# A change to a kernel

A Trainium2 kernel in Tile for eight cores. Each change is traced through the code before it is run; then its result is given, and at the end why.

## The inputs

From the reference program:

~~~python
D_MODEL = 1024
BATCH = 1
SEQ = 512
DEPTH = 1
PLE_DIM = 256
ATTN_WIDTH = D_MODEL // 2
CONV_WIDTH = D_MODEL - ATTN_WIDTH
ATTN_HEAD_DIM = 64
N_ATTN_HEADS = ATTN_WIDTH // (2 * ATTN_HEAD_DIM)
ATTN_V_DIM = 2 * ATTN_HEAD_DIM
QK_COLS = N_ATTN_HEADS * 2 * ATTN_HEAD_DIM
V_COLS = N_ATTN_HEADS * ATTN_V_DIM
IN_COLS = 2 * QK_COLS + V_COLS + 2 * CONV_WIDTH
CONV_KERNEL = 31
ROPE_THETA = 10000.0
Q_BLOCK = 128
N_PEER_HEADS = 8
N_KEYS = 128
N_EXPERTS = N_KEYS * N_KEYS
PEER_TOPK = 16
PEER_QUERY_DIM = 256
PEER_HALF = PEER_QUERY_DIM // 2
PEER_CHUNK = 128
EPS = 1e-6
kernel_name = "hymba_conv_diffattn_peer_ple"
_drawn_inputs = setup_float32
def setup_float32(seed: int = 0) -> dict:
    key = jax.random.key(0)
    ks = jax.random.split(key, 24)
    f32 = jnp.float32
    nrm = lambda k, shape, s: jax.random.normal(k, shape, f32) * s
    gain = lambda k, shape: 1.0 + 0.02 * jax.random.normal(k, shape, f32)
    L, D = DEPTH, D_MODEL
    return {
        "x": nrm(ks[0], (BATCH, SEQ, D), 1.0),
        "p": nrm(ks[1], (DEPTH, BATCH, SEQ, PLE_DIM), 1.0),
        "attn_norm_g": gain(ks[2], (L, D)),
        "w_in": nrm(ks[3], (L, D, IN_COLS), D ** -0.5),
        "lambda_q1": nrm(ks[4], (L, ATTN_HEAD_DIM), 0.1),
        "lambda_k1": nrm(ks[5], (L, ATTN_HEAD_DIM), 0.1),
        "lambda_q2": nrm(ks[6], (L, ATTN_HEAD_DIM), 0.1),
        "lambda_k2": nrm(ks[7], (L, ATTN_HEAD_DIM), 0.1),
        "subln_g": gain(ks[8], (L, ATTN_V_DIM)),
        "conv_w": nrm(ks[9], (L, CONV_KERNEL, CONV_WIDTH), CONV_KERNEL ** -0.5),
        "conv_b": nrm(ks[10], (L, CONV_WIDTH), 0.02),
        "conv_ln_g": gain(ks[11], (L, CONV_WIDTH)),
        "conv_ln_b": nrm(ks[12], (L, CONV_WIDTH), 0.02),
        "w_out": nrm(ks[13], (L, D, D), D ** -0.5),
        "ffn_norm_g": gain(ks[14], (L, D)),
        "peer_wq": nrm(ks[15], (L, D, N_PEER_HEADS * PEER_QUERY_DIM), D ** -0.5),
        "peer_keys": nrm(ks[16], (L, 2, N_KEYS, PEER_HALF), PEER_HALF ** -0.5),
        "peer_u": nrm(ks[17], (L, N_EXPERTS, D), D ** -0.5),
        "peer_v": nrm(ks[18], (L, N_EXPERTS, D), N_PEER_HEADS ** -0.5),
        "ple_norm_g": gain(ks[19], (L, D)),
        "ple_w_gate": nrm(ks[20], (L, D, D), D ** -0.5),
        "ple_w_proj": nrm(ks[21], (L, PLE_DIM, D), PLE_DIM ** -0.5),
        "final_norm_g": gain(ks[22], (D,)),
    }
def setup_float32(seed=0):
    import zlib
    import numpy as np
    out = dict(_drawn_inputs(seed))
    spreads = {}
    factors = {'subln_g': 8.811,
     'conv_ln_g': 10.033,
     'conv_ln_b': 19.228,
     'ffn_norm_g': 7.935,
     'ple_norm_g': 200.0,
     'final_norm_g': 22.378}
    for name, (base, spread) in spreads.items():
        noise = np.random.default_rng([zlib.crc32(name.encode()), seed]).standard_normal(out[name].shape)
        drawn = base * np.exp(spread * noise) if base else spread * noise
        out[name] = __import__('jax').numpy.asarray(drawn.astype(out[name].dtype))
    for name, factor in factors.items():
        out[name] = (out[name] * factor).astype(out[name].dtype)
    return out
def setup_inputs():
    return {k: jnp.asarray(v).astype(jnp.bfloat16) for k, v in setup_float32(0).items()}
~~~

## The kernel

This version passes the check below. Parts that the changes do not touch are left out, as marked.

~~~python
import numpy as np
import ml_dtypes
import concourse.bass as bass
from concourse import mybir
AL = mybir.AluOpType
AF = mybir.ActivationFunctionType
BF = mybir.dt.bfloat16
F32 = mybir.dt.float32
U32 = mybir.dt.uint32
AX = mybir.AxisListType
RG = [list(range(8))]
EIGHT = ("core_a", "core_b", "hbm")
EPS = 1e-6
# ... lines 14 to 22 left out
def _tables():
# ... lines 24 to 30 left out
    perm = np.zeros((128, 128), np.float32)
# ... lines 32 to 37 left out
    ident = np.eye(128, dtype=np.float32)
# ... lines 39 to 41 left out
    cb = np.concatenate([ident, perm, sel.reshape(128, 64), id2, iot, ir], axis=1).astype(bf)
# ... lines 43 to 46 left out
    cf = np.concatenate([pair, ident], axis=1).astype(np.float32)
# ... lines 48 to 68 left out
def kernel(tc, ins, outs):
    nc = tc.nc
    V, S, P, T, Y = nc.vector, nc.scalar, nc.gpsimd, nc.tensor, nc.sync
# ... lines 72 to 75 left out
    cf_d = nc.inline_tensor(cf_n, "t_cf")
# ... lines 77 to 79 left out
    def after(ins_, other):
        tc.add_manual_dep(ins_.ins, other.ins.name,
# ... lines 82 to 91 left out
    def exch(dst, src, pattern, gather=False, **sizes):
        with tc.collective(replica_groups=RG, shared_outs=[dst], sems=1) as cc:
            kw = dict(repeat=pattern) if gather else dict(rearrange=pattern)
            inc = cc.remote_dma_broadcast_einops(dst, src, remote_sem=cc.sems[0], sizes=sizes or None, **kw)
            cc.wait_inc(cc.sems[0], inc, acquire=[dst])
    with tc.sbuf_pool(name="const", bufs=1) as cp, \
# ... lines 98 to 100 left out
        def pmm(name="mm", shape=(128, 512), dt=F32):
            return ps.tile(list(shape), dt, name=name, tag="mm", bufs=3)
        def ptp(shape, dt=BF):
            return ps.tile(list(shape), dt, name="tp", tag="tp", bufs=1)
        def put(shape, dt=BF):
            return ps.tile(list(shape), dt, name="ut", tag="ut", bufs=2)
        def psm(shape, dt=F32, name="sm"):
            return ps.tile(list(shape), dt, name=name, tag="acc", bufs=2)
# ... lines 109 to 112 left out
        h1 = bp.tile([128, 2, 256], F32, name="h1")
        oT = bp.tile([128, 8, 32], BF, name="oT")
# ... lines 115 to 119 left out
        cb = cp.tile([128, 768], BF, name="cb")
        cf = cp.tile([128, 256], F32, name="cf")
        cu = cp.tile([128, 512 + 2 * NC], U32, name="cu")
        ident, perm, sel = cb[:, 0:128], cb[:, 128:256], cb[:, 256:320].rearrange("p (j t) -> p j t", j=2)
# ... lines 124 to 134 left out
        gB = cp.tile([128, 2, 256], BF, name="gB")
        lamv = cp.tile([128, 4, 64], BF, name="lamv")
        slg = cp.tile([128, 128], BF, name="slg")
# ... lines 138 to 141 left out
        cbb = cp.tile([128, 1], BF, name="cbb")
        cbf = cp.tile([128, 1], F32, name="cbf")
        V.memset(mhalf[:], -0.5)
        V.memset(epst[:], EPS)
# ... lines 146 to 148 left out
        def pw(ms, nm):
            rs = cp.tile(list(ms.shape), F32, name="rs" + nm)
            P.tensor_tensor(rs[:], ms, mhalf[: ms.shape[0], : ms.shape[1]], AL.pow)
            return rs
        def rstd_from(ss, scale, nm):
            ms = cp.tile([ss.shape[0], ss.shape[1]], F32, name="ms" + nm)
            V.tensor_scalar(ms[:], ss, scale, EPS, AL.mult, AL.add)
            return pw(ms[:], nm)
        uv = ins["peer_u"][0].rearrange("(a p) f -> p a f", p=128)
        ur = [None] * 16
        def load_u(a, hold=None):
            ur[a] = bp.tile([128, 1024], BF, name="uv%d" % a, tag="uv", bufs=16)
            bulk(ur[a][:], uv[:, a], hold)
        ucount = [0]
        def ugrp(n, eng, deep=False):
# ... lines 164 to 170 stand in the diff
                dst = UT[:, hf * 4:hf * 4 + 4, a * 128:(a + 1) * 128]
                if eng == "S" or (eng == "B" and hf):
                    S.copy(dst, pu[:])
                else:
                    V.tensor_copy(dst, pu[:])
        with tc.sbuf_pool(name="pa", bufs=1) as pa:
            xs = pa.tile([128, 4, 1024], BF, name="xs")
            W = pa.tile([128, 8, 512], BF, name="W")
# ... lines 179 to 182 left out
            xv = ins["x"][0]
            S.dma_start(out=cb[:, 0:256], in_=cb_d[:, 0:256])
            S.dma_start(out=vrow[0:8], in_=ins["attn_norm_g"][0].rearrange("(k p) -> k p", p=128))
            S.activation(junk0[:], mhalf[:], AF.Square)
            pv_ = ptp([128, 8])
            T.transpose(pv_[:], vrow[:], ident[0:8, 0:8])
            warm = psm((128, 256), name="warm")
            def keep_warm(n):
# ... lines 191 to 196 stand in the diff
            for b in range(4):
                off = s_ * 256 + b * 128 if b < 2 else (1 - s_) * 256 + (b - 2) * 128
                Y.dma_start(out=xs[:, b], in_=xv[bass.ds(off, 128), :])
            wv = ins["w_in"][0].rearrange("(k p) c -> p k c", p=128)
            Y.dma_start(out=W[:, :, 128:256], in_=wv[:, :, bass.ds(h_ * 128 + 512, 128)])
            Y.dma_start(out=W[:, :, 0:128], in_=wv[:, :, bass.ds(h_ * 128, 128)])
            Y.dma_start(out=cst[:, :, 0:256], in_=cs_d[:, :, bass.ds(s_ * 256, 256)])
            Y.dma_start(out=cst[:, :, 256:512], in_=cs_d[:, :, bass.ds((1 - s_) * 256, 256)])
            Y.dma_start(out=W[:, :, 448:512], in_=wv[:, :, bass.ds(pid * 64 + 2048, 64)])
            Y.dma_start(out=W[:, :, 384:448], in_=wv[:, :, bass.ds(pid * 64 + 1536, 64)])
            Y.dma_start(out=vrow2[0:15], in_=ins["conv_w"][0].rearrange("k c -> (k c)")[0:1920].rearrange("(k p) -> k p", p=128))
            Y.dma_start(out=vrow2[15:16, 0:64], in_=ins["conv_w"][0, 30:31, :])
            Y.dma_start(out=vrow2[16:20], in_=ins["conv_ln_g"][0].rearrange("(k p) -> k p", p=128))
            Y.dma_start(out=vrow2[20:24], in_=ins["conv_ln_b"][0].rearrange("(k p) -> k p", p=128))
            Y.dma_start(out=cb[:, 256:768], in_=cb_d[:, 256:768])
            Y.dma_start(out=mk[:], in_=mk_d[bass.ds(s_, 1), :, :, :].rearrange("o p b k -> (o p) b k"))
            Y.dma_start(out=W[:, :, 256:384], in_=wv[:, :, bass.ds(h_ * 128 + 1024, 128)])
# ... lines 214 to 227 stand in the diff
                bulk(wo[:, k], wov[:, k])
            kyr = pa.tile([128, 2, 128], BF, name="kyr")
            ss = pa.tile([128, 8], F32, name="ss")
            msx = pa.tile([128, 4], F32, name="msx")
            rsx = pa.tile([128, 4], F32, name="rsx")
            junk = pa.tile([128, 1024], BF, name="junk")
            junk2 = pa.tile([128, 1024], BF, name="junk2")
            aT = pa.tile([128, 8, 512], BF, name="aT")
            pts = {}
            def finish_norm(b, two=False):
                P.tensor_tensor(msx[:, b:b + 1], ss[:, b:b + 1], epst[:], AL.add)
                if two:
                    P.tensor_tensor(msx[:, b:b + 1], msx[:, b:b + 1], ss[:, b + 1:b + 2], AL.add)
                P.tensor_tensor(rsx[:, b:b + 1], msx[:, b:b + 1], mhalf[:, 0:1], AL.pow)
            def scale_x(b):
                V.tensor_scalar(xs[:, b], xs[:, b], rsx[:, b:b + 1], None, AL.mult)
            def transpose_x(b):
                for hk in range(2):
                    if b % 2 == 0:
                        pts[b // 2, hk] = put([128, 4, 256]) if b < 2 else pmm("pt", (128, 4, 256), BF)
# ... lines 248 to 259 left out
            korder = (0, 4, 1, 5, 2, 6, 3, 7)
# ... lines 261 to 282 left out
            zb = pa.tile([128, 768], BF, name="zb")
# ... lines 284 to 286 left out
            vt = pa.tile([128, 4, 128], BF, name="vt")
# ... lines 288 to 291 left out
            pzk = pmm("pz")
            for k in korder:
                T.matmul(pzk[:], W[:, k, 128:256], aT[:, k], start=k == 0, stop=k == 7)
            pzq = psm((128, 256), name="pzq")
            for k in korder:
                T.matmul(pzq[:], W[:, k, 0:128], aT[:, k, 0:256], start=k == 0, stop=k == 7)
            S.copy(zb[:, 256:768], pzk[:])
# ... lines 299 to 325 stand in the diff
                sm = pa.tile([128, 512], F32, name="sm_", bufs=4)
                V.tensor_tensor_reduce(sm[:], tile[:], mk[:, b], 1.0, 3.0e38, AL.add, AL.min, mx[:, i:i + 1])
# ... lines 328 to 346 stand in the diff
                    T.matmul(pvv[:, b], aT[:, k, b * 128:(b + 1) * 128], W[:, k, 256:384], start=k == 0, stop=k == 7)
            v_mm(0)
            v_mm(1)
            pyc = psm((128, 256), name="pyc")
# ... lines 351 to 362 stand in the diff
            rz = pa.tile([128, 4], F32, name="rz")
            def combine(b):
                V.reciprocal(rz[:, 2 * b:2 * b + 2], zz[:, 2 * b:2 * b + 2])
                V.tensor_tensor(rz[:, 2 * b + 1:2 * b + 2], rz[:, 2 * b + 1:2 * b + 2], nlam[:], AL.mult)
                dgp = pa.tile([128, 2, 128], BF, name="dgp", bufs=2)
                for c in range(2):
                    V.tensor_scalar(dgp[:, c], ident, rz[:, 2 * b + c:2 * b + c + 1], None, AL.mult)
                return dgp
            def tr_p(b, dgp, pT):
                for kb in range(4):
                    for c in range(2):
                        T.matmul(pT[:, kb], pes[2 * b + c][:, kb * 128:(kb + 1) * 128], dgp[:, c], start=c == 0, stop=c == 1)
                return pa.tile([128, 4, 128], BF, name="pcT", bufs=2)
            def pv_mm(b, pcT):
                pO = pmm("pO", (128, 128))
                for kb in range(4):
                    T.matmul(pO[:], pcT[:, kb], vt[:, kb], start=kb == 0, stop=kb == 3)
# ... lines 380 to 443 stand in the diff
            yc = pa.tile([128, 4, 64], BF, name="yc")
            V.scalar_tensor_tensor(yc[:], yt[:], 1.0, yz[:], AL.add, AL.mult)
            pk = ptp([128, 256])
            for c in range(2):
# ... lines 448 to 455 stand in the diff
            phs = []
            for b in range(2):
                ph = pmm("ph", (128, 256))
                phs.append(ph)
                for k in range(8):
                    lt = oTv[:, k] if k < 4 else yc[:, k - 4]
                    for dq in range(4):
                        m_ = T.matmul(ph[dq * 32:dq * 32 + 32, :], lt[:, b * 32:b * 32 + 32], wo[:, k, dq * 256:dq * 256 + 256],
                                      start=k == 0, stop=k == 7, tile_position=(0, dq * 32))
# ... lines 465 to 471 stand in the diff
            for b in range(2):
                V.tensor_tensor(h1[:, b], phs[b][:], xo[:, b], AL.add)
# ... lines 474 to 486 stand in the diff
                    S.copy(dst, src)
                else:
                    V.tensor_copy(dst, src)
            with tc.collective(replica_groups=RG, shared_outs=[mT[0][:], mT[1][:]], sems=2) as cc:
                incs = [cc.remote_dma_broadcast_einops(mT[c][:], mTs[c][:], remote_sem=cc.sems[c], repeat="R p q t -> S p R q t") for c in range(2)]
                for c in range(2):
                    cc.wait_inc(cc.sems[c], incs[c], acquire=[mT[c][:]])
            ugrp(8, "B", deep=True)
        with tc.sbuf_pool(name="pb", bufs=1, reuse_waits="tile") as pb:
            wg = bp.tile([128, 8, 1024], BF, name="wg", tag="wog")
            wp = pb.tile([128, 2, 1024], BF, name="wp")
            po = pb.tile([64, 256], BF, name="po")
            mvc = [mT[c][:].rearrange("p r q (j i) -> p q j r i", j=4) for c in range(2)]
            ks = [(c, q, 2 * q + c) for c in range(2) for q in range(4)]
            qT = pb.tile([128, 2, 512], BF, name="qT", tag="yr", bufs=2)
            first = None
            pqs = [pmm("pq"), pmm("pq")]
            for mc in range(2):
                for c in range(2):
                    for i in range(mc * 4, mc * 4 + 4):
                        _, q, k = ks[i]
                        m_ = T.matmul(pqs[c][:].rearrange("p (j r i) -> p j r i", j=4, r=8), wq[:, k, c * 128:(c + 1) * 128], mvc[mc][:, q], start=i == 0, stop=i == 7)
                        first = first or m_
            for c in range(2):
                for hb in range(2):
                    sl = slice(hb * 256, hb * 256 + 256)
                    if c == 0:
                        S.copy(qT[:, c, sl], pqs[c][:, sl])
# ... lines 515 to 522 stand in the diff
                Y.dma_start(out=po[b * 32:b * 32 + 32], in_=ins["p"][0, 0][bass.ds(pid * 32 + b * 256, 32), :])
            bulk(wp[:], ins["ple_w_proj"][0].rearrange("(k p) c -> p k c", p=128))
            for a in range(16):
                t = bp.tile([128, 1024], BF, name="uv%d" % (a + 16), tag="uv", bufs=16)
                bulk(t[:], vv[:, a])
                VV.append(t)
            wgv = ins["ple_w_gate"][0].rearrange("(k p) c -> p k c", p=128)
            for k in range(0, 8, 2):
                bulk(wg[:, k:k + 2], wgv[:, k:k + 2])
            fg = ins["final_norm_g"].rearrange("(o d) -> o d", o=1)
            for dq in range(4):
                Y.dma_start(out=fing[dq * 32:dq * 32 + 32], in_=fg[:, dq * 256:dq * 256 + 256].to_broadcast([32, 256]))
            psc = []
            for b in range(2):
                pscore = pmm("psc", (128, 2, 2, 128))
                for q in range(2):
                    for c in range(2):
                        T.matmul(pscore[:, q, c], qT[:, c, (b * 2 + q) * 128:(b * 2 + q + 1) * 128], kyT[:, c], start=True, stop=True)
                psc.append(pscore)
            sps = []
            for b in range(2):
                sp = pb.tile([128, 2, 2, 128], F32, name="sp", tag="ysd", bufs=2)
                V.scalar_tensor_tensor(sp[:].rearrange("p a c n -> p (a c n)").bitcast(U32), psc[b][:].rearrange("p a c n -> p (a c n)").bitcast(U32),
                                       0xFFFFFF80, cu[:, 0:512], AL.bitwise_and, AL.bitwise_or)
                sps.append(sp)
            gA = pb.tile([128, 16, 512], BF, name="gA")
            def a_tile(e):
                pA = pmm("pA")
# ... lines 551 to 559 stand in the diff
                            V.max(sv[:, q, c, rnd * 8:rnd * 8 + 8], sp[:, q, c])
                    if rnd == 0:
# ... lines 562 to 567 stand in the diff
                o = 0
                for i0, ni, nj in CAND:
                    V.tensor_tensor(cd[:, :, o:o + ni * nj].rearrange("p q (i j) -> p q i j", i=ni),
                                    sv[:, :, 0, i0:i0 + ni, None].to_broadcast([128, 2, ni, nj]),
                                    sv[:, :, 1, None, 0:nj].to_broadcast([128, 2, ni, nj]), AL.add)
                    o += ni * nj
                ef = pb.tile([128, 2, 2, 16], BF, name="ef", bufs=2)
# ... lines 575 to 577 left out
                ct = pb.tile([128, 2, 16], F32, name="ct", bufs=2)
# ... lines 579 to 584 left out
                gd = pb.tile([128, 2, 16], F32, name="gd", bufs=2)
                V.tensor_tensor(gd[:], ct[:], ct[:, :, 0:1].to_broadcast([128, 2, 16]), AL.subtract)
                ge = pb.tile([128, 2, 16], F32, name="ge", bufs=2)
                S.activation(ge[:], gd[:], AF.Exp)
                iu = pb.tile([128, 2, 2, 16], U32, name="iu", bufs=2)
                V.tensor_scalar(iu[:, :, 0], ct[:].bitcast(U32), 4, 15, AL.logical_shift_right, AL.bitwise_and)
# ... lines 591 to 602 stand in the diff
                V.tensor_tensor(val[:, :, 2], ge[:], gz[:, :, None].to_broadcast([128, 2, 16]), AL.mult)
                return val
            def send_ix(val):
                pvl = ptp([48, 2, 128])
# ... lines 607 to 613 stand in the diff
            def onehots(ix, u):
                oh1 = pb.tile([128, 128, 16], BF, name="oh1", tag="oh1", bufs=2)
                oh2 = pb.tile([128, 128, 16], BF, name="oh2", bufs=2)
                ts_ = slice(u * 16, u * 16 + 16)
                V.tensor_tensor(oh1[:], iotE[:], ix[:, 0:1, ts_].to_broadcast([128, 128, 16]), AL.is_equal)
                V.tensor_tensor(oh2[:], iotE[:], ix[:, 1:2, ts_].to_broadcast([128, 128, 16]), AL.is_equal)
                V.tensor_tensor(oh2[:], oh2[:], ix[:, 2:3, ts_].to_broadcast([128, 128, 16]), AL.mult)
                return oh1, oh2
            def g_mm(Gs, u, oh, part):
                oh1, oh2 = oh
                for t0 in range(part * 8, part * 8 + 8, 4):
                    pg = put([128, 4, 128], F32)
                    for t in range(4):
                        T.matmul(pg[:, t], oh2[:, :, t0 + t], oh1[:, :, t0 + t], start=True, stop=True)
                    S.copy(Gs[:, :, u * 16 + t0:u * 16 + t0 + 4].rearrange("p e t -> p t e"), pg[:])
            Gr = []
            def send_g(Gs):
# ... lines 631 to 671 stand in the diff
            pT2 = pb.tile([128, 2, 64], BF, name="pT2")
            S.copy(pT2[:], ppt[:])
            pe_ = pmm("pe_", (128, 2, 256))
            for b in range(2):
                for k in range(2):
# ... lines 677 to 683 stand in the diff
                H = pb.tile([128, 16, 8, 16], BF, name="H", bufs=2)
                for e0 in range(0, 16, 4):
                    V.tensor_tensor(H[:, e0:e0 + 4], gA[:, e0:e0 + 4, j * 128:(j + 1) * 128].rearrange("p e (r i) -> p e r i", r=8),
                                    Gr[b][:, :, e0:e0 + 4, q * 16:(q + 1) * 16].rearrange("p r e i -> p e r i"), AL.mult)
                return H
            ysd, yrr, accs = {}, {}, {}
            def y_mm(j, dh, H, e0=0, e1=16):
                if dh == 0 and e0 == 0:
                    ysd[j] = pb.tile([128, 1024], BF, name="ysd", tag="ysd", bufs=2)
                if e0 == 0:
                    ysd[j, dh] = pmm("pY")
                pY = ysd[j, dh]
                for e in range(e0, e1):
                    T.matmul(pY[:], H[:, e].rearrange("p r i -> p (r i)"), VV[e][:, dh * 512:dh * 512 + 512], start=e == 0, stop=e == 15)
                if e1 == 16:
                    if dh:
                        V.tensor_copy(ysd[j][:, 512:1024], pY[:])
                    else:
                        S.copy(ysd[j][:, 0:512], pY[:])
            def send_y(j):
                yr = pb.tile([128, 1024], BF, name="yr", tag="yr", bufs=2)
                exch(yr[:], ysd[j][:], "R (S i) d -> S (R i) d", S=8, R=8)
                yrr[j] = yr
            def reduce_y(j):
                b, q = divmod(j, 2)
                if q == 0:
                    accs[b] = psm((128, 256), name="acc")
                for dq in range(4):
# ... lines 712 to 731 stand in the diff
                S.copy(nT[:].rearrange("p (q c) t -> p c q t", c=2), pnt[:].rearrange("p c (q t) -> p c q t", q=4))
                r2 = rstd_from(pn[:], 1.0 / 1024, "p%d" % b)
                V.tensor_scalar(r2[:], r2[:], 0.5, None, AL.mult)
                V.tensor_tensor(h2[:], h2[:], eh[:, b], AL.add)
                fb[b] = (h2, nT, jk, r2)
            def fin3(b):
                h2, nT, jk, r2 = fb[b]
                pgt = psm((128, 256), name="pgt")
                for k in range(8):
                    for dq in range(4):
                        T.matmul(pgt[dq * 32:dq * 32 + 32, :], nT[:, k], wg[:, k, dq * 256:dq * 256 + 256],
                                 start=k == 0, stop=k == 7, tile_position=(0, dq * 32))
                tg = pb.tile([128, 256], F32, name="tg", bufs=2)
                S.activation(tg[:], pgt[:], AF.Tanh, scale=r2[:])
                h3 = pb.tile([128, 256], F32, name="h3", bufs=2)
                V.tensor_tensor(h3[:], tg[:], eh[:, b], AL.mult)
                V.tensor_tensor(h3[:], h3[:], h2[:], AL.add)
                s3 = pb.tile([128, 1], F32, name="s3", bufs=2)
                S.activation(jk[:], h3[:], AF.Square, accum_out=s3[:])
                fb[b] = (h3, s3)
            def fin4(b):
                h3, s3 = fb[b]
                pn = psm((128, 1), name="pn")
                T.matmul(pn[:], pair, s3[:], start=True, stop=True)
                r3 = rstd_from(pn[:], 1.0 / 1024, "f%d" % b)
                of = pb.tile([128, 256], BF, name="of", bufs=2)
                V.scalar_tensor_tensor(of[:], h3[:], r3[:], fing[:], AL.mult, AL.mult)
                og = pb.tile([128, 8, 256], BF, name="og", tag="oh1", bufs=2)
                exch(og[:], of[:], "R p d -> S p R d", gather=True)
                for dq in range(4):
# ... lines 762 to 802 stand in the diff
            fin3(1)
            fin4(1)
~~~

## The check

Each version is built for the chip and then run in the instruction-level simulator with its race detector on. The run must end, and the outputs must be finite and agree with the reference within bounds. A version can fail by a data race, a semaphore race, a deadlock, NaN or inf, wrong values, a read of memory that it has not written, or a refusal by the build. The simulator fills memory that was never written with NaN and refuses most reads of bytes that still belong to an earlier tile. Tile gives a tile its slot at its first write; tiles of one tag take their slots in the order in which the code first writes them, while other ready work may be reordered; a deadlock over slots is found when the kernel is built.

## Change 1, to the kernel above

~~~diff
--- before.py
+++ after.py
@@ -164,7 +164,7 @@
             for _ in range(n):
                 a, hf = divmod(ucount[0], 2)
                 ucount[0] += 1
-                pu = pmm("ut2", (128, 4, 128), BF) if deep and ucount[0] % 4 > 1 else put([128, 4, 128])
+                pu = pmm("ut2", (128, 4, 128), BF) if deep and (ucount[0] - 1) % 4 > 1 else put([128, 4, 128])
                 for k in range(4):
                     kk = hf * 4 + k
                     T.transpose(pu[:, k], ur[a][:, kk * 128:(kk + 1) * 128], ident)
@@ -191,6 +191,9 @@
                 for i in range(n):
                     T.matmul(warm[:], cb[:, 0:128], cb[:, 0:256], start=True, stop=True)
             keep_warm(20)
+            for i, n in enumerate(["lambda_q1", "lambda_k1", "lambda_q2", "lambda_k2"]):
+                P.dma_start(out=lamv[:, i], in_=ins[n][0:1, :].to_broadcast([128, 64]))
+            P.dma_start(out=slg[:], in_=ins["subln_g"][0:1, :].to_broadcast([128, 128]))
             pid = Y.partition_id()
             s_ = pid % 2
             h_ = pid // 2
@@ -214,14 +217,12 @@
             Y.dma_start(out=sc[:], in_=sc_d[bass.ds(s_, 1), :, :].rearrange("o p b -> (o p) b"))
             Y.dma_start(out=cbb[0:64], in_=ins["conv_b"][0].rearrange("(c o) -> c o", o=1))
             Y.dma_start(out=cbb[64:128], in_=ins["conv_b"][0].rearrange("(c o) -> c o", o=1))
-            for i, n in enumerate(["lambda_q1", "lambda_k1", "lambda_q2", "lambda_k2"]):
-                Y.dma_start(out=lamv[:, i], in_=ins[n][0:1, :].to_broadcast([128, 64]))
-            Y.dma_start(out=slg[:], in_=ins["subln_g"][0:1, :].to_broadcast([128, 128]))
-            Y.dma_start(out=cf[:], in_=cf_d[:, :])
+            for a in range(3):
+                load_u(a)
             x2 = xv.rearrange("(b t) d -> t b d", b=2)
             for dq in range(4):
                 Y.dma_start(out=xo[dq * 32:dq * 32 + 32], in_=x2[bass.ds(pid * 32, 32), :, dq * 256:dq * 256 + 256])
-            for a in range(6):
+            for a in range(3, 6):
                 load_u(a)
             wov = ins["w_out"][0].rearrange("(k p) c -> p k c", p=128)
             for k in range(3):
@@ -299,27 +300,32 @@
             S.activation(zb[:, 0:256], pzq[:], AF.Copy, scale=-0.125)
             V.tensor_tensor(t1[:, 256:768], pzk[:], cst[:, 0], AL.mult)
             V.scalar_tensor_tensor(t1[:, 0:256], pzq[:], -0.125, cst[:, 0, 0:256], AL.mult, AL.mult)
+            pcg = pmm("pcg", (64, 512))
+            def cg_mm(ks_):
+                for k in ks_:
+                    T.matmul(pcg[:], W[:, k, 448:512], aT[:, k], start=k == 0, stop=k == 7)
+            cg_mm(korder[0:3])
+            prk = pmm("pr")
+            T.matmul(prk[:], perm, zb[:, 256:768], start=True, stop=True)
+            cg_mm(korder[3:6])
+            prq = psm((128, 256), name="prq")
+            T.matmul(prq[:], perm, zb[:, 0:256], start=True, stop=True)
+            cg_mm(korder[6:8])
             pv2 = ptp([128, 24])
             T.transpose(pv2[:], vrow2[:], ident[0:24, 0:24])
             S.activation(gT[:, 8:24], pv2[:, 0:16], AF.Copy, scale=0.5)
             S.activation(gT[:, 24:32], pv2[:, 16:24], AF.Copy, scale=0.5)
             P.tensor_tensor(D[:], id2[:, None, :].to_broadcast([128, 16, 64]), gT[:, 8:24, None].to_broadcast([128, 16, 64]), AL.mult)
-            prk = pmm("pr")
-            T.matmul(prk[:], perm, zb[:, 256:768], start=True, stop=True)
-            prq = psm((128, 256), name="prq")
-            T.matmul(prq[:], perm, zb[:, 0:256], start=True, stop=True)
             V.tensor_tensor(t2[:, 256:768], prk[:], cst[:, 1], AL.mult)
             V.tensor_tensor(qk[:, 256:768], t1[:, 256:768], t2[:, 256:768], AL.add)
             V.tensor_tensor(t2[:, 0:256], prq[:], cst[:, 1, 0:256], AL.mult)
             V.tensor_tensor(qk[:, 0:256], t1[:, 0:256], t2[:, 0:256], AL.add)
-            pcg = pmm("pcg", (64, 512))
-            for k in korder:
-                T.matmul(pcg[:], W[:, k, 448:512], aT[:, k], start=k == 0, stop=k == 7)
             S.activation(th[:], pcg[:], AF.Tanh, scale=0.5)
             lj = pa.tile([128, 64], F32, name="lj")
             for i in range(2):
                 V.scalar_tensor_tensor(lj[:], lamv[:, 2 * i], 1.0, lamv[:, 2 * i + 1], AL.mult, AL.mult, accum_out=lam[:, i:i + 1])
             S.activation(lam[:], lam[:], AF.Exp)
+            V.tensor_copy(cbf[:], cbb[:])
             def scores(b, c, tile):
                 T.matmul(tile[:], qk[c * 64:c * 64 + 64, b * 128:(b + 1) * 128], qk[c * 64:c * 64 + 64, 256:768], start=True, stop=True)
                 i = b * 2 + c
@@ -328,19 +334,21 @@
                 pe = pa.tile([128, 512], BF, name="pe", bufs=4)
                 S.activation(pe[:], sm[:], AF.Exp, bias=mx[:, i:i + 1], scale=-1.0, accum_out=zz[:, i:i + 1])
                 pes.append(pe)
+            pcv = pmm("pcv", (64, 512))
+            def cv_mm(ks_):
+                for k in ks_:
+                    T.matmul(pcv[:], W[:, k, 384:448], aT[:, k], start=k == 0, stop=k == 7)
+            cv_mm(korder[0:4])
             scores(0, 0, pmm("pS"))
-            scores(0, 1, pmm("pS"))
-            pcv = pmm("pcv", (64, 512))
-            for k in korder:
-                T.matmul(pcv[:], W[:, k, 384:448], aT[:, k], start=k == 0, stop=k == 7)
-            V.tensor_copy(cbf[:], cbb[:])
+            scores(0, 1, put([128, 512], F32))
+            cv_mm(korder[4:8])
             V.scalar_tensor_tensor(U[0:64, :, 30:286], th[:].rearrange("p (b t) -> p b t", b=2), 1.0,
                                    pcv[:].rearrange("p (b t) -> p b t", b=2), AL.add, AL.mult)
             for b in range(2):
                 V.tensor_scalar(U[0:64, b, 0:30], U[0:64, 1 - b, 256:286], sc[0:64, b:b + 1], None, AL.mult)
             V.tensor_copy(U[64:128, :, 0:285], U[0:64, :, 1:286])
             scores(1, 0, put([128, 512], F32))
-            scores(1, 1, put([128, 512], F32))
+            scores(1, 1, pmm("pS"))
             pvv = pmm("pv", (128, 4, 128))
             def v_mm(b):
                 for k in range(8):
@@ -351,12 +359,9 @@
             for m in range(16):
                 for b in range(2):
                     T.matmul(pyc[b * 64:b * 64 + 64, :], D[:, m], U[:, b, 2 * m:2 * m + 256], start=m == 0, stop=m == 15)
-            v_mm(2)
-            v_mm(3)
             ys = pa.tile([128, 256], BF, name="ys")
             S.activation(ys[:], pyc[:], AF.Identity, bias=cbf[:])
             exch(yR[:], ys[:], "R (h p) (S i) -> S p R h i", h=2, S=8)
-            S.copy(vt[:], pvv[:])
             V.scalar_tensor_tensor(nlam[:], lam[:, 1:2], -0.2, lam[:, 0:1], AL.add, AL.subtract)
             V.tensor_scalar(slg[:], slg[:], 0.8, None, AL.mult)
             on = pa.tile([128, 2, 128], BF, name="on")
@@ -380,64 +385,72 @@
                 so = pa.tile([128, 1], F32, name="so", bufs=2)
                 S.activation(junk[:, :128], pO[:], AF.Square, accum_out=so[:])
                 return pO, so
-            def sub_norm(b, pO, so):
-                ro = rstd_from(so[:], 1.0 / 128, "o%d" % b)
+            def sub_pow(b, so):
+                ms = cp.tile([128, 1], F32, name="mso%d" % b)
+                V.tensor_scalar(ms[:], so[:], 1.0 / 128, EPS, AL.mult, AL.add)
+                return pw(ms[:], "o%d" % b)
+            def sub_norm(b, pO, ro):
                 V.scalar_tensor_tensor(on[:, b], pO[:], ro[:, 0:1], slg[:], AL.mult, AL.mult)
             dg0 = combine(0)
-            ugrp(2, "S")
             pT0 = ptp((128, 4, 128), F32)
             pcT0 = tr_p(0, dg0, pT0)
+            v_mm(2)
+            v_mm(3)
+            S.copy(vt[:], pvv[:])
             dg1 = combine(1)
             V.tensor_copy(pcT0[:], pT0[:])
             pT1 = pmm("pT1", (128, 4, 128))
             pcT1 = tr_p(1, dg1, pT1)
             S.copy(pcT1[:], pT1[:])
+            ugrp(1, "V")
             pO0, so0 = pv_mm(0, pcT0)
-            ugrp(1, "S")
             pO1, so1 = pv_mm(1, pcT1)
-            ugrp(1, "S")
             yF = pa.tile([128, 4, 2, 32], BF, name="yF")
             got = V.tensor_copy(yF[0:64], yR[:, 0::2])
             V.tensor_copy(yF[64:128, :, 0], yR[:, 1::2, 1])
             V.tensor_copy(yF[64:128, :, 1], yR[:, 1::2, 0])
             for k in range(3, 8):
                 bulk(wo[:, k], wov[:, k], got if k == 3 else None)
+            Y.dma_start(out=cf[:], in_=cf_d[:, :])
             bulk(kyr[:], ins["peer_keys"][0].rearrange("c n d -> n c d"))
+            for a in range(6, 8):
+                load_u(a)
             for i, n in enumerate(["ffn_norm_g", "ple_norm_g"]):
                 for dq in range(4):
                     Y.dma_start(out=gB[dq * 32:dq * 32 + 32, i], in_=ins[n][0:1, dq * 256:dq * 256 + 256].to_broadcast([32, 256]))
             yv = yF[:].rearrange("p k b i -> p k (b i)")
             yq = pa.tile([128, 4, 64], BF, name="yq")
             V.tensor_tensor(yq[:], yv, yv, AL.mult)
-            sub_norm(0, pO0, so0)
+            ro0 = sub_pow(0, so0)
             pst = psm([64, 2])
             for w, src in ((0, yv), (1, yq)):
                 for k in range(4):
                     T.matmul(pst[:, w:w + 1], src[:, k], onesb[:], start=k == 0, stop=k == 3)
+            ugrp(1, "S")
             st = pa.tile([64, 4], F32, name="st")
             V.tensor_scalar(st[:, 0:2], pst[:], 1.0 / 512, None, AL.mult)
             V.scalar_tensor_tensor(st[:, 2:3], st[:, 0:1], st[:, 0:1], st[:, 1:2], AL.mult, AL.subtract)
-            sub_norm(1, pO1, so1)
             rl = rstd_from(st[:, 2:3], -1.0, "ln")
-            ugrp(2, "S")
-            oTs = pa.tile([128, 256], BF, name="oTs")
-            pTo = ptp([128, 256])
-            T.transpose(pTo[:, 0:128], on[:, 0], ident)
-            T.transpose(pTo[:, 128:256], on[:, 1], ident)
-            V.tensor_copy(oTs[:], pTo[:])
-            exch(oT[:], oTs[:], "R p (S i) -> S p R i", S=8)
+            sub_norm(0, pO0, ro0)
+            ro1 = sub_pow(1, so1)
             dg = pa.tile([64, 2, 64], F32, name="dg")
             V.tensor_scalar(dg[:, 0], identf[0:64, 0:64], rl[:], None, AL.mult)
             V.tensor_scalar(dg[:, 1], dg[:, 0], st[:, 0:1], None, AL.mult)
             pbc = psm([128, 2, 64])
             T.matmul(pbc[:].rearrange("p a t -> p (a t)"), ones[0:64, :], dg[:].rearrange("p a t -> p (a t)"), start=True, stop=True)
-            ugrp(2, "S")
+            sub_norm(1, pO1, ro1)
+            oTs = pa.tile([128, 256], BF, name="oTs")
+            pTo = ptp([128, 256])
+            T.transpose(pTo[:, 0:128], on[:, 0], ident)
+            T.transpose(pTo[:, 128:256], on[:, 1], ident)
+            S.copy(oTs[:], pTo[:])
+            exch(oT[:], oTs[:], "R p (S i) -> S p R i", S=8)
             yn = pa.tile([128, 4, 64], F32, name="yn")
             yt = pa.tile([128, 4, 64], F32, name="yt")
             V.tensor_tensor(yn[:], yv, pbc[:, 0:1, :].to_broadcast([128, 4, 64]), AL.mult)
             V.tensor_tensor(yn[:], yn[:], pbc[:, 1:2, :].to_broadcast([128, 4, 64]), AL.subtract)
             yz = pa.tile([128, 4, 64], F32, name="yz")
-            ugrp(2, "V")
+            ugrp(2, "B", deep=True)
             for k in range(4):
                 S.activation(yt[:, k], yn[:, k], AF.Tanh, scale=lnT[:, k:k + 1], bias=lnT[:, 4 + k:5 + k])
                 V.tensor_scalar(yz[:, k], yn[:, k], lnT[:, k:k + 1], lnT[:, 4 + k:5 + k], AL.mult, AL.add)
@@ -448,8 +461,9 @@
                 T.transpose(pk[:, c * 128:(c + 1) * 128], kyr[:, c], ident)
             V.tensor_copy(kyT[:].rearrange("p c n -> p (c n)"), pk[:])
             P.tensor_copy(iotE[:], iot[:, :, None].to_broadcast([128, 128, 16]))
+            ugrp(8, "B", deep=True)
             warm = psm((128, 256), name="warm")
-            for i in range(8):
+            for i in range(4):
                 T.matmul(warm[:], cb[:, 0:128], cb[:, 0:256], start=True, stop=True)
             oTv = oT[:].rearrange("p (h s) i -> p h (s i)", s=2)
             first_ph = None
@@ -465,7 +479,7 @@
                         first_ph = first_ph or m_
             bulk(wq[:], ins["peer_wq"][0].rearrange("(k p) c -> p k c", p=128), first_ph)
             bulk(cu[:], cu_d[:, :])
-            for a in range(6, 10):
+            for a in range(8, 12):
                 load_u(a)
             sh = pa.tile([128, 2], F32, name="sh")
             hn = pa.tile([128, 2, 256], BF, name="hn")
@@ -474,13 +488,16 @@
                 S.activation(junk[:, b * 256:b * 256 + 256], h1[:, b], AF.Square, accum_out=sh[:, b:b + 1])
             pss = psm([128, 2])
             T.matmul(pss[:], pair, sh[:], start=True, stop=True)
+            for b in range(2):
+                V.tensor_tensor(hn[:, b], h1[:, b], gB[:, 0], AL.mult)
             rh = rstd_from(pss[:], 1.0 / 1024, "h")
-            pht = [put([128, 2, 128]) for c in range(2)]
+            drh = pa.tile([128, 2, 128], BF, name="drh")
+            pht = [pmm("pht", (128, 2, 128)) for c in range(2)]
             for b in range(2):
-                V.scalar_tensor_tensor(hn[:, b], h1[:, b], rh[:, b:b + 1], gB[:, 0], AL.mult, AL.mult)
+                V.tensor_scalar(drh[:, b], ident, rh[:, b:b + 1], None, AL.mult)
             for c in range(2):
                 for b in range(2):
-                    T.transpose(pht[c][:, b], hn[:, b, c * 128:(c + 1) * 128], ident)
+                    T.matmul(pht[c][:, b], hn[:, b, c * 128:(c + 1) * 128], drh[:, b], start=True, stop=True)
                 src = pht[c][:].rearrange("p b (q t) -> p q b t", q=4)
                 dst = mTs[c][:].rearrange("p q (b t) -> p q b t", b=2)
                 if c:
@@ -515,8 +532,8 @@
                     else:
                         V.tensor_copy(qT[:, c, sl], pqs[c][:, sl])
             ugrp(2, "S")
-            for a in range(10, 16):
-                load_u(a, first if a == 10 else None)
+            for a in range(12, 16):
+                load_u(a, first if a == 12 else None)
             VV = []
             vv = ins["peer_v"][0].rearrange("(a p) f -> p a f", p=128)
             for b in range(2):
@@ -551,9 +568,11 @@
                 for i, (c, q, k) in enumerate(ks):
                     T.matmul(pA[:].rearrange("p (j r i) -> p j r i", j=4, r=8), UT[:, k, e * 128:(e + 1) * 128], mvc[c][:, q], start=i == 0, stop=i == 7)
                 S.activation(gA[:, e], pA[:], AF.Gelu)
-            def topk(b):
+            svs = {}
+            def topk_a(b):
                 sp = sps[b]
                 sv = pb.tile([128, 2, 2, 16], F32, name="sv", bufs=2)
+                svs[b] = sv
                 for rnd in range(2):
                     for q in range(2):
                         for c in range(2):
@@ -562,6 +581,8 @@
                         for q in range(2):
                             for c in range(2):
                                 V.match_replace(sp[:, q, c], sv[:, q, c, 0:8], sp[:, q, c], -3.0e38)
+            def topk_b(b):
+                sv = svs[b]
                 eu = pb.tile([128, 2, 2, 16], U32, name="eu", bufs=2)
                 V.tensor_scalar(eu[:], sv[:].bitcast(U32), 127, None, AL.bitwise_and)
                 cd = pb.tile([128, 2, NC], F32, name="cd", bufs=2)
@@ -591,12 +612,15 @@
                 V.tensor_scalar(iu[:, :, 1], ct[:].bitcast(U32), 15, None, AL.bitwise_and)
                 iff = pb.tile([128, 4, 16], BF, name="iff", bufs=2)
                 V.tensor_copy(iff[:], iu[:].rearrange("p q c k -> p (q c) k"))
-                oh = pb.tile([128, 4, 16, 16], BF, name="oh", bufs=1)
+                oh = pb.tile([128, 4, 16, 16], BF, name="oh", tag="oh", bufs=1)
                 V.tensor_tensor(oh[:], ir[:, None, :, :].to_broadcast([128, 4, 16, 16]), iff[:, :, None, :].to_broadcast([128, 4, 16, 16]), AL.is_equal)
                 V.tensor_tensor(oh[:], oh[:], ef[:].rearrange("p q c r -> p (q c) r")[:, :, :, None].to_broadcast([128, 4, 16, 16]), AL.mult)
                 val = pb.tile([128, 2, 3, 16], BF, name="val", bufs=2)
                 with nc.allow_low_precision(reason="integers below 128 are exact in bf16"):
                     V.tensor_reduce(val[:, :, 0:2], oh[:].rearrange("p (q c) r k -> p q c k r", q=2), AX.X, AL.add)
+                svs[b] = (ge, val)
+            def topk_c(b):
+                ge, val = svs[b]
                 gz = pb.tile([128, 2], F32, name="gz", bufs=2)
                 V.tensor_reduce(gz[:], ge[:], AX.X, AL.add)
                 V.reciprocal(gz[:], gz[:])
@@ -607,7 +631,7 @@
                 for q in range(2):
                     T.transpose(pvl[:, q], val[:, q].rearrange("p v k -> p (v k)"), ident)
                 vs = pb.tile([48, 8, 2, 16], BF, name="vs", bufs=2)
-                V.tensor_copy(vs[:].rearrange("p s q i -> p q s i"), pvl[:].rearrange("p q (s i) -> p q s i", s=8))
+                S.copy(vs[:].rearrange("p s q i -> p q s i"), pvl[:].rearrange("p q (s i) -> p q s i", s=8))
                 ix = pb.tile([128, 3, 32], BF, name="ix", bufs=2)
                 exch(ix[:], vs[:].rearrange("p s q i -> p s (q i)"), "R (v k) S t -> S (R k) v t", v=3, R=8)
                 return ix
@@ -631,41 +655,47 @@
                 g = pb.tile([128, 8, 16, 32], BF, name="Gr", bufs=2)
                 exch(g[:].rearrange("p r e t -> p r (e t)"), Gs[:].rearrange("p (s e) t -> p s (e t)", s=8), "R p S f -> S p R f")
                 Gr.append(g)
+            topk_a(0)
             a_tile(0)
             ugrp(2, "S")
             a_tile(1)
             ugrp(2, "S")
+            topk_b(0)
             a_tile(2)
             ugrp(2, "S")
+            topk_a(1)
             a_tile(3)
-            val0 = topk(0)
             ugrp(2, "S")
+            val0 = topk_c(0)
+            topk_b(1)
             a_tile(4)
             a_tile(5)
             ix0 = send_ix(val0)
-            ugrp(2, "S")
             a_tile(6)
             a_tile(7)
-            ugrp(2, "S")
             a_tile(8)
-            val1 = topk(1)
+            oa = onehots(ix0, 0)
+            val1 = topk_c(1)
+            ob = onehots(ix0, 1)
             a_tile(9)
-            a_tile(10)
             ix1 = send_ix(val1)
-            oa = onehots(ix0, 0)
-            ob = onehots(ix0, 1)
-            a_tile(11)
             Gs0 = pb.tile([128, 128, 32], BF, name="Gs", bufs=1)
             g_mm(Gs0, 0, oa, 0)
+            a_tile(10)
+            g_mm(Gs0, 0, oa, 1)
+            a_tile(11)
+            g_mm(Gs0, 1, ob, 0)
             a_tile(12)
-            g_mm(Gs0, 0, oa, 1)
+            g_mm(Gs0, 1, ob, 1)
+            send_g(Gs0)
             oc = onehots(ix1, 0)
             a_tile(13)
-            g_mm(Gs0, 1, ob, 0)
             a_tile(14)
-            g_mm(Gs0, 1, ob, 1)
-            send_g(Gs0)
+            od = onehots(ix1, 1)
+            Gs1 = pb.tile([128, 128, 32], BF, name="Gs", bufs=1)
+            g_mm(Gs1, 0, oc, 0)
             a_tile(15)
+            g_mm(Gs1, 0, oc, 1)
             ppt = ptp([128, 2, 64])
             for k in range(2):
                 T.transpose(ppt[:, k], po[:, k * 128:(k + 1) * 128], ident[0:64, 0:64])
@@ -677,7 +707,7 @@
                     for dq in range(4):
                         T.matmul(pe_[dq * 32:dq * 32 + 32, b], pT2[:, k, b * 32:b * 32 + 32], wp[:, k, dq * 256:dq * 256 + 256],
                                  start=k == 0, stop=k == 1, tile_position=(0, dq * 32))
-            eh = pb.tile([128, 2, 256], F32, name="eh")
+            eh = pb.tile([128, 2, 256], F32, name="eh", tag="oh", bufs=1)
             S.mul(eh[:], pe_[:], 0.5)
             def make_h(j):
                 b, q = divmod(j, 2)
@@ -712,20 +742,26 @@
                     T.matmul(accs[b][dq * 32:dq * 32 + 32, :], sel[:, q], yrr[j][:, dq * 256:dq * 256 + 256],
                              start=q == 0, stop=q == 1, tile_position=(0, dq * 32))
             fb = {}
+            def fin_pre(b):
+                hg = pb.tile([128, 256], BF, name="hg", bufs=2)
+                V.tensor_tensor(hg[:], h1[:, b], gB[:, 1], AL.mult)
+                fb[b] = hg
             def fin0(b):
+                hg = fb[b]
+                n2 = pb.tile([128, 256], BF, name="n2", bufs=2)
+                V.tensor_tensor(n2[:], accs[b][:], gB[:, 1], AL.mult)
                 h2 = pb.tile([128, 256], F32, name="h2", bufs=2)
                 V.tensor_tensor(h2[:], accs[b][:], h1[:, b], AL.add)
                 jk = pb.tile([128, 256], BF, name="jk", bufs=2)
                 s1 = pb.tile([128, 1], F32, name="s1", bufs=2)
                 S.activation(jk[:], h2[:], AF.Square, accum_out=s1[:])
-                fb[b] = (h2, s1, jk)
+                fb[b] = (h2, s1, jk, n2, hg)
             def fin1(b):
-                h2, s1, jk = fb[b]
-                n2 = pb.tile([128, 256], BF, name="n2", bufs=2)
-                V.tensor_tensor(n2[:], h2[:], gB[:, 1], AL.mult)
-                pnt = ptp([128, 2, 128])
+                h2, s1, jk, n2, hg = fb[b]
+                pnt = ptp([128, 2, 128], F32)
                 for c in range(2):
-                    T.transpose(pnt[:, c], n2[:, c * 128:(c + 1) * 128], ident)
+                    T.matmul(pnt[:, c], hg[:, c * 128:(c + 1) * 128], ident, start=True, stop=False)
+                    T.matmul(pnt[:, c], n2[:, c * 128:(c + 1) * 128], ident, start=False, stop=True)
                 pn = psm((128, 1), name="pn")
                 T.matmul(pn[:], pair, s1[:], start=True, stop=True)
                 nT = pb.tile([128, 8, 32], BF, name="nT", bufs=2)
@@ -762,41 +798,39 @@
                     Y.dma_start(out=outs[0][0][b * 256:(b + 1) * 256, dq * 256:dq * 256 + 256].rearrange("(r i) d -> i r d", r=8),
                                 in_=og[dq * 32:dq * 32 + 32])
             H0 = make_h(0)
-            Gs1 = pb.tile([128, 128, 32], BF, name="Gs", bufs=1)
-            g_mm(Gs1, 0, oc, 0)
+            g_mm(Gs1, 1, od, 0)
             y_mm(0, 0, H0, 0, 8)
-            od = onehots(ix1, 1)
-            g_mm(Gs1, 0, oc, 1)
+            g_mm(Gs1, 1, od, 1)
+            send_g(Gs1)
             y_mm(0, 0, H0, 8, 16)
             H1 = make_h(1)
-            g_mm(Gs1, 1, od, 0)
-            y_mm(0, 1, H0, 0, 8)
-            g_mm(Gs1, 1, od, 1)
-            send_g(Gs1)
-            y_mm(0, 1, H0, 8, 16)
+            y_mm(0, 1, H0)
             send_y(0)
             y_mm(1, 0, H1)
             reduce_y(0)
             H2 = make_h(2)
             y_mm(1, 1, H1)
             send_y(1)
+            fin_pre(0)
             y_mm(2, 0, H2, 0, 12)
             reduce_y(1)
             fin0(0)
-            H3 = make_h(3)
             y_mm(2, 0, H2, 12, 16)
             fin1(0)
+            H3 = make_h(3)
+            fin_pre(1)
             y_mm(2, 1, H2, 0, 8)
-            y_mm(2, 1, H2, 8, 12)
             fin3(0)
-            y_mm(2, 1, H2, 12, 16)
+            y_mm(2, 1, H2, 8, 16)
             send_y(2)
-            y_mm(3, 0, H3, 0, 8)
             fin4(0)
-            y_mm(3, 0, H3, 8, 16)
+            y_mm(3, 0, H3)
             reduce_y(2)
             y_mm(3, 1, H3)
             send_y(3)
+            keep = psm((128, 256), name="warm")
+            for i in range(16):
+                T.matmul(keep[:], cb[:, 0:128], cb[:, 0:256], start=True, stop=True)
             reduce_y(3)
             fin0(1)
             fin1(1)
~~~

### Trace

1. Hunks in order.
- `ugrp`: the choice between PSUM tags mm and ut now uses `(ucount[0] - 1) % 4`.
- `lamv` and `slg` loads move to P before `pid`.
- The `cf` load leaves its early place on Y; the loads of U are regrouped 3 + 3.
- `pcg` is opened before `prk` and `prq` and its matmuls are interleaved with theirs.
- The `pcv` matmuls are split; scores (0,1) takes ut and (1,1) takes mm.
- `v_mm(2)`, `v_mm(3)` and the `vt` copy move after `tr_p(0)`.
- `sub_norm` is split; `cf` is loaded later and U 6, 7 earlier; the `ugrp` calls are redistributed.
- A `ugrp(8)` is added; the warm loop is 4; loads of U become 8..11, then 12..15.
- `pht` becomes fp32 mm tiles filled by matmuls with `drh`.
- `topk` splits into a, b and c through `svs`; `vs` is copied by S.
- The `a_tile` and one-hot sequence is reordered; two `ugrp` calls are gone.
- `eh` takes tag oh; `hg` and `n2` feed an accumulating transpose; the tail is reordered with a `keep` tile.

2. `ugrp` index. Before the call `ucount[0]` is c; `a, hf = divmod(c, 2)`; then it is c+1, so the new test is `c % 4 > 1`. With `deep`, c = 2, 3 take mm, c = 0, 1 take ut. Both tiles are `[128,4,128]` BF, 1 KiB, inside one bank. Only the tag changes.

3. P loads of `lamv` and `slg`. The tiles come from pool cp, opened before them; readers are the `lj` multiply and the 0.8 scaling, both later in the code. Plain copies from GpSimd are legal. Tile supplies the waits. Closed by `P.dma_start(out=lamv[:, i], ...)` standing before every printed reader.

4. `cf`. Is `identf` or `pair` read before the moved load? The first printed reader of `identf` is `V.tensor_scalar(dg[:, 0], identf[0:64, 0:64], ...)`, after `Y.dma_start(out=cf[:], ...)`. `pair` is first read at `pss`, later still. The load may sit behind the `wo` loads that wait for `got`, but `got` needs only `yR`, which needs `ys` and not `cf`. No cycle.

5. The mm tag, three slots. From pzk to pO1, first writes run pzk, pcg, pr, pcv, pS00, pS11, pvv, pT1, pO0, pO1. pcv may take pzk's slot, whose readers (`S.copy`, the `t1` multiply) precede. pS00 needs pcg or pr back: readers are `th` and `t2`, both written earlier in the code and independent of pcv. pS11 needs pS00's slot or the one of pcg's and pr's that pS00 left, while pcv is freed by the `U` multiply after `cv_mm(korder[4:8])`. pvv stays open until `S.copy(vt[:], pvv[:])`, which stands before pT1. No wait points forward.

6. Interleaved accumulation. `cg_mm(korder[0:3])`, [3:6], [6:8] give 3+3+2 = 8 matmuls, with start at k == 0 (first) and stop at k == 7 (last of korder). Between them only `prk` (mm, another bank) and `prq` (acc, another bank) set start. The Trainium skill's PSUM page limits a clear to one bank's quadrants, so the partial sums of pcg stay. pcv, 4+4, has only the scores tiles between. `v_mm(2)` clears bits over pvv while b = 0, 1 are finished; data stay, since only bits are cleared.

7. `sub_pow`, `sub_norm`. `ms` and `rs` have names mso0/mso1 and rso0/rso1, so no slot is shared. `ro0` is written by P from SBUF. pO0 and pO1 are held in mm until `on` is written; `ugrp(2, "B", deep=True)` comes after both, asking mm for c = 2, 3. Fine.

8. Loads and counts of U. Loads: 0..2, 3..5, 6..7, 8..11, 12..15 = 16 tiles, every `ur[a]` set before use as long as c stays behind. `ugrp(1,"V")` c=0, `ugrp(1,"S")` c=1, `ugrp(2)` c=2,3, the new `ugrp(8)` c=4..11 (a to 5, loaded to 7), the old `ugrp(8)` c=12..19 (a to 9, loaded to 11), `ugrp(2,"S")` c=20,21 (a=10). Good so far.

9. Does the count reach 32? Each a needs two groups, hf 0 and 1, since `dst = UT[:, hf*4:hf*4+4, a*128:(a+1)*128]`. Old code: 2+1+1+2+2+2 = 10, +8 = 18, +2 = 20, then six `ugrp(2, "S")` among the a_tiles = 12, total 32 = 2 × 16. Any call in left-out lines would have made a 33rd group index `ur[16]`, out of range, so the printed calls are all of them. New code: 1+1+2+8 = 12, +8 = 20, +2 = 22. After that the calls following `a_tile(0)`, `a_tile(1)`, `a_tile(2)`, `a_tile(3)` remain: c = 22,23 (a=11), 24,25 (12), 26,27 (13), 28,29 (14). The two after `send_ix(val0)` and `a_tile(7)` are removed. Total 30.

10. Follow a = 15. c = 30 and 31 never run, so `ur[15]` is loaded and never transposed, and `UT[:, 0:8, 1920:2048]` gets no write. `a_tile(15)` still runs and its matmuls take `UT[:, k, e * 128:(e + 1) * 128]` with e = 15, columns 1920 to 2047, for eight k. No other printed line writes UT. The declaration of UT is in left-out lines; whether its bytes are fresh or were some earlier tile's, they hold no data of this tile. The read is unconditional and on every core.

11. `pht`. Each is `[128,2,128]` F32, 1 KiB; `out = hn.T @ diag(rh)` with both operands bf16. `drh` is written by V before use. The mm slots of `phs` are freed by the `h1` adds earlier. Values carry one more bf16 rounding, small.

12. `topk` split. `svs[0]` holds sv until `topk_b(0)`, then `(ge, val)` for `topk_c(0)`; b = 1 likewise. val is built by b for v 0:2 and by c for v = 2 before `send_ix`. `oh` is bufs=1 and both uses end before `eh`, equal at 2048 bytes per partition, is first written.

13. One-hots. oh1 and oh2 have two slots: oa, ob, then oc after `g_mm(Gs0, 0, oa, 1)`, od after `g_mm(Gs0, 1, ob, 1)`. Gs has one slot; Gs1 is first written after `send_g(Gs0)`. No forward wait. All parts of Gs1 are written before `send_g(Gs1)`.

14. Tail. `fin1` adds hg and n2 transposes per c, start then stop back to back; c = 1's start clears bits over finished c = 0 only. `keep` takes an acc slot beside accs[1]; nobody reads it, and pn follows it. Two live acc tiles at most.

15. Weighing. The one fault found is certain on every schedule: 30 of 32 groups of U are transposed, and `a_tile(15)` reads a block of UT never written. Nothing earlier stops the build or races by the printed lines. The forecast is a refused read of unwritten memory at `a_tile(15)`, ahead of any NaN that would follow through `gA[:, 15]`.

Verdict before the run: it reads memory that it has not written, or goes out of bounds (chance of passing: 3 in 100).

### Result

The version read memory that it had not written, or went out of bounds.

~~~text
concourse.bass_interp.WorkerFailure: Worker process crashed during simulation: 2 (exit code 1), 3 (exit code 1), 5 (exit code 1), 6 (exit code 1), 7 (exit code 1), 8 (exit code 1)
Worker 2 raised RuntimeError: Attempt to read data for sbuf tensor UT_105 (id: 6) accessed memory that's uninitialized
(The other workers' errors are in this exception's `raised`, and on stderr.)
~~~

## Trying a fix

Steps 9 and 10 found this fault: worker 2's uninitialized UT_105 is UT, whose columns 1920 to 2047 lack groups 30 and 31 of 32. One `ugrp(2, "S")` restored after `send_ix(val0)` supplies both before `a_tile(15)`; a second would index `ur[16]`.

~~~diff
--- before.py
+++ after.py
@@ -672,4 +672,5 @@
             a_tile(5)
             ix0 = send_ix(val0)
+            ugrp(2, "S")
             a_tile(6)
             a_tile(7)
~~~

The count becomes 1+1+2+8+8+2+8+2 = 32, so `a` ends at 15 and both halves of every U block are written before `a_tile(15)`. No tile or space is added beyond two turns of tag ut; `VV[15]` again waits for the reads of `ur[15]`, which stand before any need for it. The risk left is a fault in the reordered tail or in memory reuse that the refused read hid. Chance of passing: 85 in 100.

The patched version passed the check.

The pass confirms that 32 groups fill what the expert tiles read and that no second fault was hidden behind the refused read in the simulator; the patched version was not run on a chip. The patch cures the fault and keeps every other line of the change. It gives up only one of the two removed calls. Any place after `load_u(15)` and before `a_tile(15)` in the code would supply the same groups.

## Why change 1 failed

The simulator refuses most reads of SBUF that was never written, here the matmuls' read of `UT`, and the code's own count decides what is written: sixteen tiles of two halves need 32 groups. Before the change, the six `ugrp(2, "S")` calls among the expert tiles brought the total to exactly that. By the code a chip would be harmed too: the matmuls would take whatever bytes lie there, making `gA[:, 15]` and the sums over it wrong.

The trace in hindsight. Steps 9 and 10 decided it, and both hold: the recount gives 32 groups before, 30 after, 32 in the patched version. Step 9 ruled out `ugrp` calls in left-out lines by arithmetic rather than by sight, since a further group would index `ur[16]`. Step 10 left open whether the bytes of `UT` were fresh or another tile's; the message says uninitialized. The closings of steps 2 to 7 and 11 to 14 agree with the patched version's pass in the simulator, which keeps all those edits; that tests them together and settles nothing about a chip. Step 11 miscounts, without bearing on the failure: before, only `hn` was rounded to bf16 ahead of an exact transpose. Now `hn` and `drh` are each rounded, and their product is rounded once more in the copy to `mTs` if that tile is bf16 (its declaration is left out). That makes two more roundings, not one, and the outputs stayed within the bounds.

To carry over. When a change redistributes calls that advance a shared counter, such as `ugrp`, add up all their arguments again and compare the total with the number of blocks that later loops read (here 2 × 16 = 32).
